# A change to a kernel

A Trainium2 kernel in Tile. Each change is traced through the code before it is run; then its result is given, and at the end why.

## The inputs

From the reference program:

~~~python
D_MODEL = 1024
BATCH = 1
SEQ = 2048
DEPTH = 2
N_A_LAYERS = DEPTH // 2
N_B_LAYERS = DEPTH - N_A_LAYERS
GLA_HEADS = 4
GLA_KEY_DIM = D_MODEL // 2
GLA_VAL_DIM = D_MODEL
GLA_HEAD_K = GLA_KEY_DIM // GLA_HEADS
GLA_HEAD_V = GLA_VAL_DIM // GLA_HEADS
GLA_GATE_RANK = 16
GLA_GATE_NORMALIZER = 16.0
GLA_CHUNK = 64
GLA_SPLITS = [GLA_KEY_DIM, 2 * GLA_KEY_DIM, 2 * GLA_KEY_DIM + GLA_VAL_DIM, 2 * GLA_KEY_DIM + 2 * GLA_VAL_DIM]
GLA_IN_DIM = 2 * GLA_KEY_DIM + 2 * GLA_VAL_DIM + GLA_GATE_RANK
SB_HEADS = 16
SB_HEAD_DIM = D_MODEL // SB_HEADS
SB_WIDTH = SB_HEADS * SB_HEAD_DIM
SB_QBLOCK = 128
RMS_EPS = 1e-6
kernel_name = 'yoco_gla_stickbreaking_adaln'
_first_inputs = setup_inputs
_narrow_inputs = setup_inputs
~~~

The reference program's inputs, by name, type and shape:

~~~text
x: float32 [1, 2048, 1024]
c: float32 [1, 1024]
norm_gain: float32 [2, 1024]
w_ada: float32 [2, 1024, 3072]
b_ada: float32 [2, 3072]
gla_w_in: float32 [1, 1024, 3088]
gla_w_gk2: float32 [1, 16, 512]
gla_b_gk: float32 [1, 512]
gla_o_gain: float32 [1, 256]
gla_w_out: float32 [1, 1024, 1024]
kv_gain: float32 [1024]
kv_w_ada: float32 [1024, 2048]
kv_b_ada: float32 [2048]
w_kv: float32 [1024, 2048]
sb_w_in: float32 [1, 1024, 2048]
sb_w_out: float32 [1, 1024, 1024]
final_gain: float32 [1024]
~~~

## The kernel

This version passes the check below.

~~~python
from contextlib import ExitStack, nullcontext
import numpy as np
import concourse.bass as bass
import concourse.tile as tile
from concourse import mybir
from concourse._compat import with_exitstack
F32 = mybir.dt.float32
F32R = mybir.dt.float32r
AF = mybir.ActivationFunctionType
ALU = mybir.AluOpType
PSUM = bass.MemoryType.PSUM
DRAM = bass.MemoryType.DRAM
P = 128
D = 1024
KT = D // P
SEQ = 2048
TG = 512
NG = SEQ // TG
GH = 4
GV = 256
SBP = 8
EPS = 1e-6
GAINS = (("norm_gain", 16), ("kv_gain", 8), ("final_gain", 8), ("o_gain", 2))
VECS = GAINS + (("c", 8), ("b_ada", 48), ("kv_b_ada", 16), ("b_gk", 4))
GN = 16.0
QS = 128.0 ** -0.5
SCALE_B = 64.0 ** -0.5
@with_exitstack
def yoco_kernel(ctx: ExitStack, tc: tile.TileContext, I: dict, O: dict):
    nc = tc.nc
    cpool = ctx.enter_context(tc.tile_pool(name="cpool", bufs=1))
    act = ctx.enter_context(tc.tile_pool(name="act", bufs=12))
    wraw = ctx.enter_context(tc.tile_pool(name="wraw", bufs=3))
    wsp = ctx.enter_context(tc.tile_pool(name="wsp", bufs=10))
    m4 = ctx.enter_context(tc.tile_pool(name="m4", bufs=14))
    m2 = ctx.enter_context(tc.tile_pool(name="m2", bufs=22))
    pl = ctx.enter_context(tc.tile_pool(name="pl", bufs=4, space=PSUM))
    pz = ctx.enter_context(tc.tile_pool(name="pz", bufs=2, space=PSUM))
    pw = ctx.enter_context(tc.tile_pool(name="pw", bufs=2, space=PSUM))
    po = pl
    dram = ctx.enter_context(tc.tile_pool(name="dram", bufs=1, space=DRAM))
    def t2(name, dt=F32):
        return m2.tile([P, TG], dt, tag="m2", name=name)
    def t4(name, shape, dt=F32):
        return m4.tile(shape, dt, tag="m4", name=name)
    def tact(name):
        return act.tile([P, 2, TG], F32R, tag="act", name=name)
    def bank(pool, name):
        return pool.tile([P, 512], F32, tag=pool.name, name=name)
    PE, ACT, DVE = mybir.EngineType.PE, mybir.EngineType.Activation, mybir.EngineType.DVE
    ctx.enter_context(tc.manual_schedule(engines={PE}))
    ident = cpool.tile([P, P], F32, tag="ident", name="ident")
    nc.gpsimd.memset(ident, 1.0)
    nc.gpsimd.affine_select(ident, ident, pattern=[[-1, P]], compare_op=ALU.is_equal,
                            fill=0.0, base=0, channel_multiplier=1)
    mean_d = cpool.tile([P, P], F32, tag="mean_d", name="mean_d")
    nc.vector.memset(mean_d, 1.0 / D)
    mean_v = cpool.tile([P, P], F32, tag="mean_v", name="mean_v")
    nc.vector.memset(mean_v, 1.0 / GV)
    ones = cpool.tile([P, 1], F32, tag="ones", name="ones")
    nc.vector.memset(ones, 1.0)
    epsc = cpool.tile([P, 1], F32, tag="epsc", name="epsc")
    nc.vector.memset(epsc, EPS)
    vecs = cpool.tile([P, sum(n for _, n in VECS)], F32, tag="vecs", name="vecs")
    nc.sync.dma_start(vecs, I["vecs"])
    off, V = 0, {}
    for name, n in VECS:
        V[name] = vecs[:, off:off + n]
        off += n
    gains = vecs[:, 0:sum(n for _, n in GAINS)]
    nc.vector.tensor_scalar(gains, gains, -0.5, None, op0=ALU.mult)
    c_col, b_ada, norm_gain = V["c"], V["b_ada"], V["norm_gain"]
    kv_b_ada, kv_gain, final_gain = V["kv_b_ada"], V["kv_gain"], V["final_gain"]
    b_gk, o_gain = V["b_gk"], V["o_gain"]
    s_col = cpool.tile([P, KT], F32, tag="s_col", name="s_col")
    nc.scalar.activation(s_col, c_col, AF.Sigmoid)
    nc.vector.tensor_tensor(s_col, s_col, c_col, op=ALU.mult)
    mods = {}
    def load_half(name, src, hf):
        raw = wraw.tile([P, 4, 256], F32, tag="wraw", name=f"wr_{name}_{hf}")
        nc.sync.dma_start(raw, src[:, 4 * hf:4 * hf + 4, :])
        hi = wsp.tile([P, 4, 256], F32R, tag="wsp", name=f"wh_{name}_{hf}")
        lo = wsp.tile([P, 4, 256], F32R, tag="wsp", name=f"wl_{name}_{hf}")
        return raw, hi, lo
    def load_split(name, src):
        out = []
        for hf in range(2):
            raw, hi, lo = load_half(name, src, hf)
            nc.scalar.activation(hi, raw, AF.Copy)
            nc.vector.tensor_tensor(lo, raw, hi.bitcast(F32), op=ALU.subtract)
            out += [(hi[:, j], lo[:, j]) for j in range(4)]
        return out
    def load_scaled(name, src, out, a):
        for hf in range(2):
            raw, hi, lo = load_half(name, src, hf)
            out += [(hi[:, j], lo[:, j]) for j in range(4)]
            for j in range(4):
                kt = 4 * hf + j
                s = a[:, kt:kt + 1]
                with relaxed(100):
                    nc.scalar.activation(hi[:, j], raw[:, j], AF.Copy, scale=s)
                    nc.vector.scalar_tensor_tensor(lo[:, j], raw[:, j], s, hi[:, j].bitcast(F32),
                                                 op0=ALU.mult, op1=ALU.subtract)
                yield
    def mm3(out, w, blk, x, order=range(KT), first=True, last=True):
        end = len(order) - 1
        for i, kt in enumerate(order):
            hi, lo = w[kt]
            hi = hi[:, blk * P:(blk + 1) * P]
            lo = lo[:, blk * P:(blk + 1) * P]
            nc.tensor.matmul(out, hi, x[kt][0], start=first and i == 0, stop=False)
            nc.tensor.matmul(out, hi, x[kt][1], start=False, stop=False)
            nc.tensor.matmul(out, lo, x[kt][0], start=False, stop=last and i == end)
            yield
    def urgent():
        return tc.high_priority(offset=1000)
    def relaxed(n):
        return tc.high_priority(offset=-n) if n else nullcontext()
    def result(gen):
        while True:
            try:
                next(gen)
            except StopIteration as e:
                return e.value
    def run(gen):
        for _ in gen:
            pass
    def chain(*gens):
        for x in gens:
            yield from x
    def pause(n):
        for _ in range(n):
            yield
    def weave(main, *sides):
        for i, _ in enumerate(main):
            for gen, start, every in sides:
                if i >= start and (i - start) % every == 0:
                    next(gen, None)
    class Sumsq:
        def __init__(self, name, n=TG, later=0):
            self.name, self.n, self.acc = name, n, t2(f"ss_{name}")[:, 0:n]
            self.count, self.later = 0, later
        def add(self, x):
            i, self.count = self.count, self.count + 1
            with relaxed(self.later):
                if i == 0:
                    nc.scalar.activation(self.acc, x, AF.Square)
                else:
                    s = t2(f"sq_{self.name}_{i}")[:, 0:self.n]
                    nc.scalar.activation(s, x, AF.Square)
                    nc.vector.tensor_tensor(self.acc, self.acc, s, op=ALU.add)
    def sumsq_steps(name, xs, later=0):
        ss = Sumsq(name, later=later)
        for x in xs:
            ss.add(x)
            yield
        return ss.acc
    def rstd(name, sq, mean, n=TG):
        ms = bank(po, f"ms_{name}")[:, 0:n]
        sq = sq if isinstance(sq, list) else [sq]
        for i, x in enumerate(sq):
            nc.tensor.matmul(ms, mean, x, start=i == 0, stop=i == len(sq) - 1)
        r = t2(f"r_{name}")[:, 0:n]
        q = t2(f"rq_{name}")[:, 0:n]
        nc.scalar.activation(r, ms, AF.Ln, bias=epsc)
        nc.scalar.activation(r, r, AF.Exp, scale=-0.5)
        nc.scalar.activation(q, r, AF.Square)
        nc.vector.scalar_tensor_tensor(q, ms, epsc, q, op0=ALU.add, op1=ALU.mult)
        nc.vector.scalar_tensor_tensor(r, q, -3.0, r, op0=ALU.add, op1=ALU.mult)
        return r
    def split(hi, lo, src):
        nc.scalar.activation(hi, src, AF.Copy)
        nc.vector.tensor_tensor(lo, src, hi.bitcast(F32), op=ALU.subtract)
        return hi, lo
    def ada_rows(name, w, j, pool):
        acc = t4(f"aa_{name}_{j}", [P, D])
        for kt in range(KT):
            raw = pool.tile([P, D], F32, tag=pool.name, name=f"wa_{name}_{j}_{kt}")
            nc.sync.dma_start(raw, w[kt * P:(kt + 1) * P, j * D:(j + 1) * D])
            s = s_col[:, kt:kt + 1]
            if kt == 0:
                nc.vector.tensor_scalar(acc, raw, s, None, op0=ALU.mult)
            else:
                nc.vector.scalar_tensor_tensor(acc, raw, s, acc, op0=ALU.mult, op1=ALU.add)
            yield
        return acc
    def ada_sum(pc, acc):
        for f in range(8):
            nc.tensor.matmul(pc[:, f:f + 1], acc[:, f * P:(f + 1) * P], ones, start=True, stop=True)
    def new_cond(name, n):
        mods[name] = cpool.tile([P, 8 * n], F32, tag=f"cond_{name}", name=f"cond_{name}")
        return mods[name]
    def ada(name, w, b, j0, n):
        cond = new_cond(name, n)
        for j in range(n):
            acc = yield from ada_rows(name, w, j0 + j, wraw)
            for _ in range(3):
                yield
            pc = bank(po, f"pc_{name}_{j}")
            ada_sum(pc, acc)
            nc.vector.tensor_tensor(cond[:, 8 * j:8 * j + 8], pc[:, 0:8],
                                    b[:, 8 * (j0 + j):8 * (j0 + j) + 8], op=ALU.add)
            yield
    def modulation(name, gain, cond):
        a = cpool.tile([P, KT], F32, tag=f"a_{name}", name=f"a_{name}")
        nc.vector.scalar_tensor_tensor(a, cond[:, 8:16], 1.0, gain, op0=ALU.add, op1=ALU.mult)
        return a, cond[:, 0:8]
    x1_d = [dram.tile([P, KT, TG], F32, tag=f"x1_{g}", name=f"x1_{g}") for g in range(NG)]
    xn_d = [dram.tile([P, KT, 2, TG], F32, tag=f"xn_{g}", name=f"xn_{g}") for g in range(NG)]
    og_d = [dram.tile([P, SBP, TG], F32, tag=f"og_{g}", name=f"og_{g}") for g in range(NG)]
    def load_x(g, i, name="x"):
        t = t4(f"{name}_{g}_{i}", [P, 2, TG])
        nc.sync.dma_start(t, I["x"][g][:, 2 * i:2 * i + 2, :])
        return [t[:, 0], t[:, 1]]
    def normed_in(T):
        r = rstd(f"x{T.g}", T.ss, mean_d)
        yield
        yield
        for i in range(4):
            xs = load_x(T.g, i, "xx")
            for j in range(2):
                modulate(T, 2 * i + j, xs[j], r)
                yield
    def new_h(g, kt):
        name = f"h_{g}_{kt}"
        return tact(name) if kt < 4 else t4(name, [P, 2, TG], F32R)
    def modulate(T, kt, src, r):
        a, b = mods["l0m"]
        h = new_h(T.g, kt)
        xn = t2(f"xn_{T.g}_{kt}")
        nc.vector.tensor_tensor(xn, src, r, op=ALU.mult)
        nc.scalar.activation(xn, xn, AF.Identity, bias=b[:, kt:kt + 1], scale=a[:, kt:kt + 1])
        T.hs.append(split(h[:, 0], h[:, 1], xn))
    def start():
        T = start_group(0)
        w = I["w_ada"][0]
        rows = [ada_rows("l0", w, j, act) for j in range(2)]
        xs, sq = [], []
        for i in range(4):
            xs += load_x(0, i)
            for kt in (2 * i, 2 * i + 1):
                sq.append(t2(f"sq_x0_{kt}"))
                nc.scalar.activation(sq[kt], xs[kt], AF.Square)
        for _ in range(6):
            next(rows[0])
        r = rstd("x0", sq, mean_d)
        cond, pcs = new_cond("l0", 2), []
        for j in range(2):
            acc = result(rows[j])
            if j:
                gate_weights()
                ahead.append(next(blocks))
            pcs.append(bank(po, f"pc_l0_{j}"))
            ada_sum(pcs[j], acc)
        for j in range(2):
            cols = slice(8 * j, 8 * j + 8)
            nc.vector.tensor_tensor(cond[:, cols], pcs[j][:, 0:8], b_ada[:, cols], op=ALU.add)
        a, b = mods["l0m"] = modulation("l0", norm_gain[:, 0:8], cond)
        def scaled(kt):
            h = new_h(0, kt)
            xn = t2(f"xn_0_{kt}")
            nc.vector.scalar_tensor_tensor(xn, xs[kt], a[:, kt:kt + 1], r, op0=ALU.mult, op1=ALU.mult)
            nc.scalar.activation(h[:, 0], xn, AF.Identity, bias=b[:, kt:kt + 1])
            return h, xn
        ready = [scaled(0)]
        for kt in range(KT):
            if kt + 1 < KT:
                ready.append(scaled(kt + 1))
            h, xn = ready[kt]
            nc.vector.scalar_tensor_tensor(h[:, 1], xn, b[:, kt:kt + 1], h[:, 0].bitcast(F32),
                                           op0=ALU.add, op1=ALU.subtract)
            T.hs.append((h[:, 0], h[:, 1]))
        return T
    masks = cpool.tile([P, 2, TG], mybir.dt.bfloat16, tag="masks", name="masks")
    nc.gpsimd.memset(masks, 1.0)
    nc.gpsimd.memset(masks[:, 0].rearrange("p (c t) -> p c t", t=64)[:, :, 0:1], 0.0)
    nc.gpsimd.memset(masks[:, 1].rearrange("p (c t) -> p c t", t=128)[:, :, 0:1], 0.0)
    states = [t4(f"state{i}", [P, GH, GV]) for i in range(2)]
    nc.gpsimd.memset(states[0], 0.0)
    lrw = cpool.tile([P, KT, 32], F32R, tag="lrw", name="lrw")
    gk2 = cpool.tile([96, 512], F32R, tag="gk2", name="gk2")
    def gate_weights():
        raw = m2.tile([P, KT, 16], F32, tag="m2", name="lrw_raw")
        nc.sync.dma_start(raw, I["w_lr"])
        raw2 = m2.tile([96, 512], F32, tag="m2", name="gk2_raw")
        nc.sync.dma_start(raw2, I["w_gk2"])
        with urgent():
            nc.scalar.activation(lrw[:, :, 0:16], raw, AF.Copy)
            nc.vector.tensor_tensor(lrw[:, :, 16:32], raw, lrw[:, :, 0:16].bitcast(F32), op=ALU.subtract)
            nc.scalar.activation(gk2, raw2, AF.Copy)
            nc.vector.tensor_tensor(gk2[64:96], raw2[64:96], gk2[64:96].bitcast(F32), op=ALU.subtract)
    def gate_low_rank(T):
        pr = bank(po, f"plr_{T.g}")
        for kt in range(KT):
            nc.tensor.matmul(pr[0:32], lrw[:, kt], T.hs[kt][0], start=kt == 0, stop=False)
            nc.tensor.matmul(pr[0:32], lrw[:, kt], T.hs[kt][1], start=False, stop=kt == KT - 1)
            yield
        T.lr = t2(f"lr_{T.g}", F32R)
        with urgent():
            hi, lo, again = T.lr[0:32], T.lr[32:64], T.lr[64:96]
            nc.scalar.activation(hi, pr[0:32], AF.Copy)
            nc.scalar.activation(again, pr[0:32], AF.Copy)
            nc.vector.tensor_tensor(lo, pr[0:32], hi.bitcast(F32), op=ALU.subtract)
    def gate(T, h):
        n = f"{T.g}_{h}"
        u = bank(po, f"u_{n}")
        nc.tensor.matmul(u, gk2[:, h * P:(h + 1) * P], T.lr[0:96], start=True, stop=True)
        bg = b_gk[:, h:h + 1]
        gk = t2(f"gk_{n}")
        e = t2(f"e_{n}")
        nc.vector.tensor_scalar(gk, u, bg, 0.0, op0=ALU.add, op1=ALU.min)
        nc.scalar.activation(e, u, AF.Abs, bias=bg)
        nc.scalar.activation(e, e, AF.Exp, scale=-1.0)
        nc.scalar.activation(e, e, AF.Ln, bias=1.0)
        nc.vector.tensor_tensor(gk, gk, e, op=ALU.subtract)
        b64 = e
        b128 = t2(f"b128_{n}")
        b64c = b64.rearrange("p (c t) -> p c t", t=64)
        b128c = b128.rearrange("p (c t) -> p c t", t=128)
        nc.vector.tensor_tensor_scan(b64, masks[:, 0], gk, 0.0, ALU.mult, ALU.add)
        nc.vector.tensor_tensor_scan(b128, masks[:, 1], gk, 0.0, ALU.mult, ALU.add)
        bl = m2.tile([P, 8], F32, tag="bl", name=f"bl_{n}", bufs=2)
        nc.vector.tensor_scalar(bl[:, 0:4], b128c[:, :, 127], 1.0 / GN, None, op0=ALU.mult)
        nc.vector.tensor_scalar(bl[:, 4:8], b64c[:, 0::2, 63], 1.0 / GN, None, op0=ALU.mult)
        G = Piece()
        G.ke, G.kf, G.kn, G.qe, G.qf = gk, t2(f"kf_{n}"), t2(f"kn_{n}"), b64, b128
        nc.scalar.activation(G.ke, b64, AF.Exp, scale=-1.0 / GN)
        for s in range(4):
            nc.scalar.activation(G.kf[:, s * P:(s + 1) * P], b128[:, s * P:(s + 1) * P], AF.Exp,
                                 bias=bl[:, s:s + 1], scale=-1.0 / GN)
            nc.scalar.activation(G.kn[:, s * 64:(s + 1) * 64], b64c[:, 2 * s, :], AF.Exp,
                                 bias=bl[:, 4 + s:5 + s], scale=-1.0 / GN)
        nc.scalar.activation(G.qe, b64, AF.Exp, scale=1.0 / GN)
        nc.scalar.activation(G.qf, b128, AF.Exp, scale=1.0 / GN)
        G.dec = m2.tile([P, 4], F32, tag="dec", name=f"dec_{n}", bufs=3)
        nc.scalar.activation(G.dec, bl[:, 0:4], AF.Exp)
        T.G[h] = G
    def qkv(T, h):
        n = f"{T.g}_{h}"
        wv = next_weight()
        v = t4(f"v_{n}", [P, 4, GV])
        for half in range(2):
            pv = bank(pl, f"pv_{n}_{half}")
            steps = [(kt, s) for s in range(2) for kt in range(KT)]
            if T.g == h == half == 0:
                steps.sort()
            for i, (kt, s) in enumerate(steps):
                o = pv[:, s * GV:(s + 1) * GV]
                hi, lo = wv[kt]
                t0 = (2 * half + s) * P
                xh, xl = T.hs[kt][0][:, t0:t0 + P], T.hs[kt][1][:, t0:t0 + P]
                nc.tensor.matmul(o, xh, hi, start=i == 0, stop=False)
                nc.tensor.matmul(o, xh, lo, start=False, stop=False)
                nc.tensor.matmul(o, xl, hi, start=False, stop=i == len(steps) - 1)
                if i % 2:
                    yield
            with urgent():
                nc.scalar.activation(v[:, 2 * half:2 * half + 2], pv, AF.Copy)
        wkq = next_weight()
        G = T.G[h]
        G.v = v
        pk = bank(pl, f"pk_{n}")
        yield from mm3(pk, wkq, 0, T.hs)
        with urgent():
            nc.vector.tensor_tensor(G.ke, pk, G.ke, op=ALU.mult)
            kn = G.kn[:, 0:256].rearrange("p (c t) -> p c t", t=64)
            nc.vector.tensor_tensor(kn, pk.rearrange("p (c t) -> p c t", t=64)[:, 0::2, :], kn, op=ALU.mult)
            nc.vector.tensor_tensor(G.kf, pk, G.kf, op=ALU.mult)
        pq = bank(pl, f"pq_{n}")
        yield from mm3(pq, wkq, 1, T.hs)
        with urgent():
            nc.vector.scalar_tensor_tensor(G.qe, pq, QS, G.qe, op0=ALU.mult, op1=ALU.mult)
            nc.vector.scalar_tensor_tensor(G.qf, pq, QS, G.qf, op0=ALU.mult, op1=ALU.mult)
    def gla(T, h):
        n = f"{T.g}_{h}"
        G = T.G.pop(h)
        psc = bank(pw, f"psc_{n}")
        for s in range(4):
            c0 = s * P
            nc.tensor.matmul(psc[:, c0:c0 + P], G.ke[:, c0:c0 + P], G.qe[:, c0:c0 + P], start=True, stop=True)
            nc.tensor.matmul(psc[0:64, c0 + 64:c0 + P], G.kn[:, s * 64:(s + 1) * 64],
                             G.qe[:, c0 + 64:c0 + P], start=True, stop=True)
            yield
        sc = t2(f"sc_{n}")
        with urgent():
            nc.scalar.activation(sc, psc, AF.Copy)
        sc3 = sc.rearrange("p (c t) -> p c t", t=P)
        nc.gpsimd.affine_select(sc3, sc3, pattern=[[0, 4], [1, P]], compare_op=ALU.is_ge,
                                fill=0.0, base=0, channel_multiplier=-1)
        pkt = bank(pw, f"pkt_{n}")
        for s in range(4):
            nc.tensor.transpose(pkt[:, s * P:(s + 1) * P], G.kf[:, s * P:(s + 1) * P], ident)
        kft = t2(f"kft_{n}")
        with urgent():
            nc.vector.tensor_copy(kft, pkt)
        for _ in range(6):
            yield
        pos = [bank(pz, f"po_{n}_{v2}") for v2 in range(2)]
        old, new = states[T.g % 2][:, h], states[(T.g + 1) % 2][:, h]
        part = t4(f"st_{n}", [P, 3, GV])
        st = [old] + [part[:, i] for i in range(3)] + [new]
        for s in range(4):
            cols = slice(s * P, (s + 1) * P)
            for v2 in range(2):
                nc.tensor.matmul(pos[v2][:, cols], G.v[:, s, v2 * P:(v2 + 1) * P], sc[:, cols],
                                 start=s == 0, stop=False)
            if s % 2 == 0:
                pst = bank(pw, f"pst_{n}_{s}")
            inc = [pst[:, i * GV:(i + 1) * GV] for i in range(2)]
            nc.tensor.matmul(inc[s % 2], kft[:, cols], G.v[:, s], start=True, stop=True)
            if s % 2:
                with urgent():
                    for i in range(2):
                        j = s - 1 + i
                        nc.vector.scalar_tensor_tensor(st[j + 1], st[j], G.dec[:, j:j + 1], inc[i],
                                                       op0=ALU.mult, op1=ALU.add)
            yield
        for _ in range(8):
            yield
        for s in range(4):
            cols = slice(s * P, (s + 1) * P)
            for v2 in range(2):
                nc.tensor.matmul(pos[v2][:, cols], st[s][:, v2 * P:(v2 + 1) * P], G.qf[:, cols],
                                 start=False, stop=s == 3)
            yield
        with urgent():
            ss = result(sumsq_steps(f"o{n}", pos))
        for _ in range(5):
            yield
        r = rstd(f"o{n}", ss, mean_v)
        on = t4(f"on_{n}", [P, 2, TG])
        for v2 in range(2):
            nc.vector.scalar_tensor_tensor(on[:, v2], pos[v2], o_gain[:, v2:v2 + 1], r,
                                           op0=ALU.mult, op1=ALU.mult)
        T.on[h] = on
        yield
    def out_gate(T, h):
        n = f"{T.g}_{h}"
        wg = next_weight()
        for v2 in range(2):
            pg = bank(pl, f"pg_{n}_{v2}")
            yield from mm3(pg, wg, v2, T.hs)
            sg = t2(f"sg_{n}_{v2}")
            nc.scalar.activation(sg, pg, AF.Sigmoid)
            nc.vector.tensor_tensor(sg, pg, sg, op=ALU.mult)
            T.sg[h, v2] = sg
    def gated(T, h):
        on = T.on.pop(h)
        for v2 in range(2):
            sg = T.sg.pop((h, v2))
            nc.vector.tensor_tensor(sg, on[:, v2], sg, op=ALU.mult)
            og = tact(f"og_{T.g}_{h}_{v2}")
            T.og.append(split(og[:, 0], og[:, 1], sg))
    def out_proj(T):
        g = T.g
        gt = mods["g0"]
        T.x1 = []
        for fp in range(4):
            w = next_weight()
            x1 = t4(f"x1_{g}_{fp}", [P, 2, TG])
            nc.sync.dma_start(x1, I["x"][g][:, 2 * fp:2 * fp + 2, :])
            py = [bank(pl, f"py_{g}_{2 * fp + j}") for j in range(2)]
            for hf in range(2) if fp == 0 else ():
                for j in range(2):
                    yield from mm3(py[j], w, j, T.og, range(4 * hf, 4 * hf + 4), hf == 0, hf == 1)
            for j in range(2):
                f = 2 * fp + j
                if fp:
                    yield from mm3(py[j], w, j, T.og)
                with relaxed(100):
                    nc.vector.scalar_tensor_tensor(x1[:, j], py[j], gt[:, f:f + 1], x1[:, j],
                                                 op0=ALU.mult, op1=ALU.add)
                T.x1.append(x1[:, j])
            nc.sync.dma_start(x1_d[g][:, 2 * fp:2 * fp + 2, :], x1)
    def normed_out(T):
        g = T.g
        ss = yield from sumsq_steps(f"y{g}", T.x1, 100)
        for _ in range(10):
            yield
        r = rstd(f"y{g}", ss, mean_d)
        for f in range(KT):
            nc.vector.tensor_tensor(T.x1[f], T.x1[f], r, op=ALU.mult)
            xn = tact(f"x1n_{g}_{f}")
            split(xn[:, 0], xn[:, 1], T.x1[f])
            nc.sync.dma_start(xn_d[g][:, f], xn.bitcast(F32))
            yield
    class Piece:
        pass
    def start_group(g):
        T = Piece()
        T.g, T.hs, T.G, T.on, T.sg, T.og = g, [], {}, {}, {}, []
        return T
    def squares_in(T):
        T.ss = yield from sumsq_steps(f"x{T.g}", (x for i in range(4) for x in load_x(T.g, i)))
    def call(f, *a):
        f(*a)
        yield
    def weight_blocks():
        for g in range(NG):
            seq = [("v", 0), ("kq", 0), ("v", 1), ("kq", 1), ("v", 2), ("kq", 2), ("g", 0),
                   ("v", 3), ("kq", 3), ("g", 1), ("g", 2), ("g", 3)] + [("out0", i) for i in range(4)]
            for kind, i in seq:
                yield load_split(f"{kind}{g}_{i}", I["w_" + kind][i])
    blocks = weight_blocks()
    ahead = []
    def next_weight():
        if not ahead:
            ahead.append(next(blocks))
        w = ahead.pop()
        n = next(blocks, None)
        if n is not None:
            ahead.append(n)
        return w
    sides = []
    def spawn(gen, delay=0, every=1):
        sides.append([gen, delay, every])
        return gen
    def play(main):
        for _ in main:
            for f in list(sides):
                if f[1] > 0:
                    f[1] -= 1
                else:
                    f[1] = f[2] - 1
                    try:
                        next(f[0])
                    except StopIteration:
                        sides.remove(f)
    def heads(T):
        for h in range(GH):
            while T.ready <= h:
                yield
            yield from gla(T, h)
    def gates(T):
        for h in range(GH):
            while h not in T.on or (h, 1) not in T.sg:
                yield
            gated(T, h)
            yield
    def is_ready(T):
        T.ready += 1
        yield
    biases = cpool.tile([P, 4 * SBP], F32, tag="biases", name="biases")
    def bias_sums(i):
        which, m = (("w_kv", "kvm"), ("w_qg", "l1m"))[i]
        b = mods[m][1]
        def total(p, acc):
            pb = bank(po, f"pb_{i}_{p}")[:, 0:2 * P]
            for j in range(2):
                nc.tensor.transpose(pb[:, j * P:(j + 1) * P], acc[:, j * P:(j + 1) * P], ident)
            at = 4 * p + 2 * i
            nc.vector.tensor_reduce(biases[:, at:at + 2], pb.rearrange("p (j t) -> p j t", j=2),
                                    axis=mybir.AxisListType.X, op=ALU.add)
        def load(p, hf):
            raw = wsp.tile([P, 4, 256], F32R, tag="wsp", name=f"wb_{i}_{p}_{hf}").bitcast(F32)
            nc.sync.dma_start(raw, I[which][p][:, 4 * hf:4 * hf + 4, :])
            return raw
        seq = [(p, hf) for p in range(SBP) for hf in range(2)]
        raw, before = load(*seq[0]), None
        for n, (p, hf) in enumerate(seq):
            yield
            if hf == 0:
                acc = t2(f"bs_{i}_{p}")[:, 0:2 * P]
            with relaxed(200):
                for j in range(4):
                    kt = 4 * hf + j
                    s = b[:, kt:kt + 1]
                    if kt == 0:
                        nc.vector.tensor_scalar(acc, raw[:, j], s, None, op0=ALU.mult)
                    else:
                        nc.vector.scalar_tensor_tensor(acc, raw[:, j], s, acc, op0=ALU.mult, op1=ALU.add)
            if hf == 0 and before:
                total(*before)
            before = p, acc
            if n + 1 < len(seq):
                raw = load(*seq[n + 1])
        yield
        total(*before)
    def layer0():
        with tc.manual_schedule(engines={PE, ACT, DVE, mybir.EngineType.SP}):
            T = start()
        after = iter(())
        slow = ada("g0", I["w_ada"][0], b_ada, 2, 1)
        for g in range(NG):
            T.ready = 0
            first = qkv(T, 0)
            for _ in gate_low_rank(T):
                if g == 0:
                    next(first)
            spawn(slow, 1, 9)
            spawn(call(gate, T, 0), 3)
            spawn(after, 10, 2)
            extra = spawn(bias_sums(g - 2), 10, 12) if g > 1 else iter(())
            mix, gat = spawn(heads(T)), spawn(gates(T))
            N = start_group(g + 1) if g + 1 < NG else None
            for h, g_h in ((0, ()), (1, ()), (2, (0,)), (3, (1, 2, 3))):
                if h + 1 < GH:
                    spawn(call(gate, T, h + 1), 14)
                yield from first if h == 0 else qkv(T, h)
                spawn(is_ready(T), 6)
                for i in g_h:
                    if i == 2 and N:
                        spawn(squares_in(N), 8, 1)
                    yield from out_gate(T, i)
            run(mix)
            run(gat)
            into = normed_in(N) if N else prepare_pair(0)
            spawn(into, 2, 4 if N else 3)
            yield from out_proj(T)
            run(into)
            run(slow)
            run(extra)
            after = normed_out(T)
            if g == 0:
                slow = ada("kv", I["kv_w_ada"], kv_b_ada, 0, 2)
            if g == 1:
                mods["kvm"] = modulation("kv", kv_gain, mods["kv"])
                slow = ada("l1", I["w_ada"][1], b_ada[:, 24:48], 0, 3)
            if g == 2:
                mods["l1m"] = modulation("l1", norm_gain[:, 8:16], mods["l1"])
                mods["g1"] = mods["l1"][:, 16:24]
            T = N
        last.append(after)
    A, B = slice(0, 64), slice(64, 128)
    def new_weights(p):
        W = Piece()
        W.w = {}
        return W
    def pair_weights(p, W, i):
        which, m = (("w_kv", "kvm"), ("w_qg", "l1m"))[i]
        W.w[which] = []
        return load_scaled(f"{which}{p}", I[which][p], W.w[which], mods[m][0])
    def pair_bias(p, i):
        at = 4 * p + 2 * i
        return biases[:, at:at + 1], biases[:, at + 1:at + 2]
    LIN_STEPS = 4 * KT + 1
    def pair_linear(p, g, W, Ls):
        L = Piece()
        prev = Ls[g - 1] if g else None
        Ls.append(L)
        xs = []
        for kt in range(KT):
            x = tact(f"xb_{p}_{g}_{kt}")
            nc.sync.dma_start(x.bitcast(F32), xn_d[g][:, kt])
            xs.append((x[:, 0], x[:, 1]))
        n = f"{p}_{g}"
        pv = bank(pl, f"lv_{n}")
        yield from mm3(pv, W.w["w_kv"], 1, xs)
        bk, bv = pair_bias(p, 0)
        vt = t2(f"vt_{n}")
        nc.scalar.activation(vt, pv, AF.Identity, bias=bv)
        L.last = m2.tile([P, 1], F32, tag="vlast", name=f"vl_{n}", bufs=2)
        nc.gpsimd.tensor_copy(L.last, vt[:, TG - 1:TG])
        dv = t2(f"dv_{n}")
        nc.vector.tensor_tensor(dv[:, 1:], vt[:, 0:TG - 1], vt[:, 1:], op=ALU.subtract)
        if prev is None:
            nc.gpsimd.tensor_scalar(dv[:, 0:1], vt[:, 0:1], -1.0, None, op0=ALU.mult)
        else:
            nc.gpsimd.tensor_tensor(dv[:, 0:1], prev.last, vt[:, 0:1], op=ALU.subtract)
        pk = bank(pl, f"lk_{n}")
        yield from mm3(pk, W.w["w_kv"], 0, xs)
        L.k = t4(f"k_{n}", [P, 2, TG], F32R)
        nc.scalar.activation(L.k[A, 0], pk[A], AF.Identity, bias=bk[A])
        nc.scalar.activation(L.k[B, 1], pk[B], AF.Identity, bias=bk[B])
        nc.vector.scalar_tensor_tensor(L.k[B, 0], pk[A], bk[A], L.k[A, 0].bitcast(F32),
                                       op0=ALU.add, op1=ALU.subtract)
        nc.vector.scalar_tensor_tensor(L.k[A, 1], pk[B], bk[B], L.k[B, 1].bitcast(F32),
                                       op0=ALU.add, op1=ALU.subtract)
        pq = bank(pl, f"lq_{n}")
        yield from mm3(pq, W.w["w_qg"], 0, xs)
        bq, bgt = pair_bias(p, 1)
        L.q = t4(f"q_{n}", [P, 2, TG], F32R)
        L.ql = [t2(f"ql{h}_{n}", F32R) for h in range(2)]
        nc.scalar.activation(L.q[A, 0], pq[A], AF.Identity, bias=bq[A])
        nc.scalar.activation(L.q[B, 1], pq[B], AF.Identity, bias=bq[B])
        nc.vector.scalar_tensor_tensor(L.ql[0][A], pq[A], bq[A], L.q[A, 0].bitcast(F32),
                                       op0=ALU.add, op1=ALU.subtract)
        nc.vector.scalar_tensor_tensor(L.ql[1][B], pq[B], bq[B], L.q[B, 1].bitcast(F32),
                                       op0=ALU.add, op1=ALU.subtract)
        for x in (L.q[:, 0], L.q[:, 1]), L.ql:
            nc.sync.dma_start(x[0][B].bitcast(F32), x[0][A].bitcast(F32))
            nc.sync.dma_start(x[1][A].bitcast(F32), x[1][B].bitcast(F32))
        pg = bank(pl, f"lg_{n}")
        for i, _ in enumerate(mm3(pg, W.w["w_qg"], 1, xs)):
            yield
            if i == 5:
                pd = bank(pl, f"pd_{n}")
                for s in range(4):
                    nc.tensor.transpose(pd[:, s * P:(s + 1) * P], dv[:, s * P:(s + 1) * P], ident)
                L.v = t4(f"v2_{n}", [P, 4, 2, 2, 64], F32R)
                pd4 = pd.rearrange("p (s h d) -> p s h d", s=4, h=2)
                nc.scalar.activation(L.v[:, :, :, 0], pd4, AF.Copy)
                nc.vector.tensor_tensor(L.v[:, :, :, 1], pd4, L.v[:, :, :, 0].bitcast(F32), op=ALU.subtract)
        L.g = t2(f"g_{n}")
        nc.scalar.activation(L.g, pg, AF.Sigmoid, bias=bgt)
        nc.vector.scalar_tensor_tensor(L.g, pg, bgt, L.g, op0=ALU.add, op1=ALU.mult)
    class Unit:
        def __init__(self, p, g, h, c, Ls, before):
            self.p, self.g, self.h, self.c = p, g, h, c
            self.Ls, self.before = Ls, before
            self.diag = c == g
            self.n = f"{p}_{g}_{h}_{c}"
            self.S, self.split = [], []
        def scores(self, tb):
            L, h, diag = self.Ls[self.g], self.h, self.diag
            k = self.Ls[self.c].k
            w = (tb + 1) * P if diag else TG
            tcol = slice(tb * P, (tb + 1) * P)
            z = bank(pz, f"z_{self.n}_{tb}")[:, 0:w]
            nc.tensor.matmul(z, L.q[:, h, tcol], k[:, h, 0:w], start=True, stop=False)
            nc.tensor.matmul(z, L.ql[h][:, tcol], k[:, h, 0:w], start=False, stop=True)
            s_ = t2(f"S_{self.n}_{tb}")
            s = s_[:, 0:w]
            nc.scalar.activation(s, z, AF.Sigmoid, scale=-SCALE_B)
            if diag:
                nc.gpsimd.affine_select(s[:, w - P:], s[:, w - P:], pattern=[[-1, P]],
                                        compare_op=ALU.is_gt, fill=1.0, base=0, channel_multiplier=1)
            nc.vector.tensor_tensor_scan(s[:, ::-1], s[:, ::-1], s[:, ::-1],
                                       1.0 if diag else self.before.S[tb][:, 0:1], ALU.mult, ALU.min)
            self.S.append(s_)
        def turn(self, sb):
            t0 = sb if self.diag else 0
            pt = bank(pw, f"pt_{self.n}_{sb}")
            for tb in range(t0, 4):
                nc.tensor.transpose(pt[:, tb * P:(tb + 1) * P], self.S[tb][:, sb * P:(sb + 1) * P], ident)
            hi = t2(f"sh_{self.n}_{sb}", F32R)[:, t0 * P:]
            lo = t2(f"sl_{self.n}_{sb}", F32R)[:, t0 * P:]
            nc.scalar.activation(hi, pt[:, t0 * P:], AF.Copy, bias=-1.0)
            nc.vector.scalar_tensor_tensor(lo, pt[:, t0 * P:], -1.0, hi.bitcast(F32),
                                           op0=ALU.add, op1=ALU.subtract)
            self.split.append((hi, lo))
        def values(self, sb):
            if self.diag and sb == 0:
                self.o = bank(po, f"o_{self.n}")
            elif sb == 0:
                self.o = self.before.o
            t0 = sb if self.diag else 0
            o = self.o[:, t0 * P:]
            v = self.Ls[self.c].v[:, sb, self.h].rearrange("p a d -> p (a d)")
            hi, lo = self.split[sb]
            nc.tensor.matmul(o, v, hi, start=self.diag and sb == 0, stop=False)
            nc.tensor.matmul(o, v, lo, start=False, stop=self.c == 0 and sb == 3)
            if self.c == 0 and sb == 3:
                self.finish()
        def finish(self):
            p, g, h = self.p, self.g, self.h
            L = self.Ls[g]
            mine = slice(64 * h, 64 * h + 64)
            other = slice(64 - 64 * h, 128 - 64 * h)
            if h == 0:
                L.o = t2(f"oB_{p}_{g}")
            tmp = t2(f"ot_{p}_{g}_{h}")
            nc.scalar.activation(tmp[mine], self.o[other], AF.Copy)
            nc.vector.tensor_tensor(L.o[mine], self.o[mine], tmp[mine], op=ALU.add)
            if h == 1:
                nc.vector.tensor_tensor(L.o, L.o, L.g, op=ALU.mult)
                if p < SBP - 1:
                    nc.sync.dma_start(og_d[g][:, p], L.o)
                else:
                    last_ogs[g][p] = split(t2(f"ogh_{g}", F32R), t2(f"ogl_{g}", F32R), L.o)
    FINAL_STEPS = 8 * KT
    last_ogs = {g: {} for g in range(NG)}
    def final_inputs(g):
        for i in range(SBP - 1):
            name = f"ogs_{g}_{i}"
            og = tact(name) if g % 2 == 0 or i < 5 else t4(name, [P, 2, TG], F32R)
            raw = og[:, 1].bitcast(F32)
            nc.sync.dma_start(raw, og_d[g][:, i, :])
            with relaxed(50):
                last_ogs[g][i] = split(og[:, 0], og[:, 1], raw)
            yield
    def final(g, t0=0, n=TG):
        gt = mods["g1"]
        cols = slice(t0, t0 + n)
        ogs = [tuple(x[:, cols] for x in last_ogs[g][i]) for i in range(SBP)]
        name = f"{g}_{t0}"
        x2s = []
        ss = Sumsq(f"f{name}", n)
        ahead = [load_split(f"f{name}_0", I["w_out1"][0])]
        for fp in range(4):
            w = ahead.pop()
            if fp < 3:
                ahead.append(load_split(f"f{name}_{fp + 1}", I["w_out1"][fp + 1]))
            x2 = t4(f"x2_{name}_{fp}", [P, 2, TG])[:, :, 0:n]
            nc.sync.dma_start(x2, x1_d[g][:, 2 * fp:2 * fp + 2, cols])
            pys = [bank(pl, f"pf_{name}_{2 * fp + j}")[:, 0:n] for j in range(2)]
            for hf in range(2):
                for j in range(2):
                    yield from mm3(pys[j], w, j, ogs, range(4 * hf, 4 * hf + 4), hf == 0, hf == 1)
            for j in range(2):
                f = 2 * fp + j
                with relaxed(100):
                    nc.vector.scalar_tensor_tensor(x2[:, j], pys[j], gt[:, f:f + 1], x2[:, j],
                                                   op0=ALU.mult, op1=ALU.add)
                x2s.append(x2[:, j])
                ss.add(x2[:, j])
        r = rstd(f"f{name}", ss.acc, mean_d, n)
        for f in range(KT):
            with relaxed(400):
                nc.vector.scalar_tensor_tensor(x2s[f], x2s[f], final_gain[:, f:f + 1], r,
                                               op0=ALU.mult, op1=ALU.mult)
            nc.sync.dma_start(O["y"][g][:, f, cols], x2s[f])
    LAG_T, LAG_V = 5, 2
    AHEAD = (0.1, 0.0, 0.15, 0.6)
    Ws = {}
    def prepare_pair(p):
        Ws[p] = new_weights(p)
        for i in range(2):
            yield from pair_weights(p, Ws[p], i)
    def layer1(after):
        Ls = {p: [] for p in range(SBP)}
        weave(pair_linear(0, 0, Ws[0], Ls[0]), (after, 0, 2))
        turns, values = [], []
        def final_all():
            seq = [final(g) for g in range(NG - 1)]
            seq += [final(NG - 1, i * TG // 2, TG // 2) for i in range(2)]
            for i, gen in enumerate(seq):
                ahead = final_inputs(i + 1) if i + 1 < NG else iter(())
                if i == 0:
                    yield from final_inputs(0)
                for j in range(FINAL_STEPS):
                    next(gen)
                    if i and j == (8 if i < 4 else 14):
                        run(seq[i - 1])
                    if j >= 32 and j % 4 == 0:
                        next(ahead, None)
                    yield
                run(ahead)
            run(seq[-1])
        finals = final_all()
        def step(gens, at):
            for f in gens:
                gen, n, f0, f1 = f[:4]
                want = min(n, int(n * (at - f0) / (f1 - f0) + 1e-6))
                while f[4] < want:
                    next(gen, None)
                    f[4] += 1
        def projections():
            for p in range(SBP):
                for g in range(NG):
                    side, start, every = iter(()), 0, 2
                    if g == 0:
                        if p == 0:
                            continue
                        side = pair_weights(p, Ws[p], 1)
                    elif g == NG - 1 and p + 1 < SBP:
                        Ws[p + 1] = new_weights(p + 1)
                        side, start = pair_weights(p + 1, Ws[p + 1], 0), LIN_STEPS // 2
                    for i, _ in enumerate(pair_linear(p, g, Ws[p], Ls[p])):
                        if i >= start and (i - start) % every == 0:
                            next(side, None)
                        yield
                    run(side)
                    yield
        stream = projections()
        made = [0]
        def project(n):
            while made[0] < n and next(stream, 0) is None:
                made[0] += 1
        for p in range(SBP):
            for g in range(NG):
                units = []
                for h in range(2):
                    before = None
                    for c in range(g, -1, -1):
                        before = Unit(p, g, h, c, Ls[p], before)
                        units.append(before)
                fill = [[after, 26, 0, 1, 0]] if p == 0 and g < 2 else []
                if p == SBP - 1 and g + 1 == NG:
                    fill.append([finals, FINAL_STEPS + SBP - 1, 0, 1.0, 0])
                n0, n1 = made[0], int(LIN_STEPS * (NG * p + g + 1 + AHEAD[g]))
                steps = [(u, j) for u in units for j in range(4)]
                def go(at):
                    step(fill, at)
                    project(n0 + int(at * (n1 - n0) + 1e-6))
                for i, (u, j) in enumerate(steps):
                    u.scores(j)
                    turns.append((u, j))
                    go((i + 0.7) / len(steps))
                    if len(values) > LAG_V:
                        v = values.pop(0)
                        v[0].values(v[1])
                    go((i + 1) / len(steps))
                    if len(turns) > LAG_T:
                        t = turns.pop(0)
                        t[0].turn(t[1])
                        values.append(t)
                project(LIN_STEPS * (NG * p + g + 1))
                for f in fill:
                    if f[0] is not finals and (f[0] is not after or g):
                        run(f[0])
        while turns or values:
            for _ in range(3):
                next(finals)
            if turns:
                t = turns.pop(0)
                t[0].turn(t[1])
                values.append(t)
            for _ in range(3):
                next(finals)
            if len(values) > (LAG_V if turns else 0):
                v = values.pop(0)
                v[0].values(v[1])
        run(finals)
    last = []
    play(layer0())
    layer1(last[0])
def _col(a):
    a = np.asarray(a).reshape(-1)
    return np.ascontiguousarray(a.reshape(-1, P).T)
def _blocks(w, n):
    w = np.asarray(w)
    return np.ascontiguousarray(w.reshape(KT, P, w.shape[1] // n, n).transpose(2, 1, 0, 3))
def _pair(a, b, n=P):
    return np.ascontiguousarray(np.concatenate([_blocks(a, n), _blocks(b, n)], axis=3))
def layout(inp):
    inp = {k: np.asarray(v) for k, v in inp.items()}
    wi = inp["gla_w_in"][0]
    kd = 512
    return {
        "x": np.ascontiguousarray(inp["x"][0].reshape(NG, TG, KT, P).transpose(0, 3, 2, 1)),
        "vecs": np.concatenate([_col(inp[{"b_gk": "gla_b_gk", "o_gain": "gla_o_gain"}.get(name, name)])
                                for name, _ in VECS], axis=1),
        "w_ada": inp["w_ada"],
        "kv_w_ada": inp["kv_w_ada"],
        "w_kq": _pair(wi[:, kd:2 * kd], wi[:, 0:kd]),
        "w_v": _blocks(wi[:, 2 * kd:2 * kd + D], 256),
        "w_g": _blocks(wi[:, 2 * kd + D:2 * kd + 2 * D], 256),
        "w_lr": _blocks(wi[:, 2 * kd + 2 * D:], 16)[0],
        "w_gk2": np.tile(inp["gla_w_gk2"][0], (6, 1)),
        "w_out0": _blocks(inp["gla_w_out"][0], 256),
        "w_kv": _pair(inp["w_kv"][:, :D], inp["w_kv"][:, D:]),
        "w_qg": _pair(inp["sb_w_in"][0][:, :D], inp["sb_w_in"][0][:, D:]),
        "w_out1": _blocks(inp["sb_w_out"][0], 256),
    }
def kernel(**inputs):
    import concourse.bacc as _bacc
    from concourse.bass_utils import run_bass_kernel_spmd as _run
    nc = _bacc.Bacc("TRN2", target_bir_lowering=False, num_devices=1)
    arrays, I = {}, {}
    for name, a in layout(inputs).items():
        arrays[f"in_{name}_dram"] = a = np.ascontiguousarray(a)
        I[name] = nc.dram_tensor(f"in_{name}_dram", a.shape, mybir.dt.from_np(a.dtype), kind="ExternalInput").ap()
    O = {"y": nc.dram_tensor("out_y_dram", (NG, P, KT, TG), F32, kind="ExternalOutput").ap()}
    with tile.TileContext(nc) as tc:
        yoco_kernel(tc, I, O)
    r = _run(nc, [arrays], core_ids=[0])
    y = r.results[0]["out_y_dram"]
    return np.ascontiguousarray(y.transpose(0, 3, 2, 1).reshape(1, SEQ, D))
~~~

## The check

Each version is built for the chip and then run in the instruction-level simulator with its race detector on. The run must end, and the outputs must be finite and agree with the reference within bounds. A version can fail by a data race, a semaphore race, a deadlock, NaN or inf, wrong values, a read of memory that it has not written, or a refusal by the build. The simulator fills memory that was never written with NaN and refuses most reads of bytes that still belong to an earlier tile. Tile gives a tile its slot at its first write; tiles of one tag take their slots in the order in which the code first writes them, while other ready work may be reordered; a deadlock over slots is found when the kernel is built.

## Change 1, to the kernel above

~~~diff
--- before.py
+++ after.py
@@ -1,3 +1,4 @@
+import itertools
 from contextlib import ExitStack, nullcontext
 import numpy as np
 import concourse.bass as bass
@@ -270,6 +271,7 @@
             nc.vector.scalar_tensor_tensor(h[:, 1], xn, b[:, kt:kt + 1], h[:, 0].bitcast(F32),
                                            op0=ALU.add, op1=ALU.subtract)
             T.hs.append((h[:, 0], h[:, 1]))
+        ahead.append(next(blocks))
         return T
     masks = cpool.tile([P, 2, TG], mybir.dt.bfloat16, tag="masks", name="masks")
     nc.gpsimd.memset(masks, 1.0)
@@ -506,10 +508,9 @@
     def next_weight():
         if not ahead:
             ahead.append(next(blocks))
-        w = ahead.pop()
-        n = next(blocks, None)
-        if n is not None:
-            ahead.append(n)
+        w = ahead.pop(0)
+        if not ahead:
+            ahead.extend(itertools.islice(blocks, 1))
         return w
     sides = []
     def spawn(gen, delay=0, every=1):
@@ -545,22 +546,23 @@
         which, m = (("w_kv", "kvm"), ("w_qg", "l1m"))[i]
         b = mods[m][1]
         def total(p, acc):
-            pb = bank(po, f"pb_{i}_{p}")[:, 0:2 * P]
-            for j in range(2):
+            pb = bank(po, f"pb_{i}_{p}")
+            for j in range(4):
                 nc.tensor.transpose(pb[:, j * P:(j + 1) * P], acc[:, j * P:(j + 1) * P], ident)
-            at = 4 * p + 2 * i
-            nc.vector.tensor_reduce(biases[:, at:at + 2], pb.rearrange("p (j t) -> p j t", j=2),
+            out = biases.rearrange("p (n i j) -> p n i j", i=2, j=2)[:, p:p + 2, i]
+            nc.vector.tensor_reduce(out, pb.rearrange("p (n j t) -> p n j t", n=2, j=2),
                                     axis=mybir.AxisListType.X, op=ALU.add)
         def load(p, hf):
             raw = wsp.tile([P, 4, 256], F32R, tag="wsp", name=f"wb_{i}_{p}_{hf}").bitcast(F32)
             nc.sync.dma_start(raw, I[which][p][:, 4 * hf:4 * hf + 4, :])
             return raw
         seq = [(p, hf) for p in range(SBP) for hf in range(2)]
-        raw, before = load(*seq[0]), None
+        raw, accs = load(*seq[0]), []
         for n, (p, hf) in enumerate(seq):
             yield
-            if hf == 0:
-                acc = t2(f"bs_{i}_{p}")[:, 0:2 * P]
+            if p % 2 == hf == 0:
+                accs.append((p, t2(f"bs_{i}_{p}")))
+            acc = accs[-1][1][:, p % 2 * 256:p % 2 * 256 + 256]
             with relaxed(200):
                 for j in range(4):
                     kt = 4 * hf + j
@@ -569,13 +571,13 @@
                         nc.vector.tensor_scalar(acc, raw[:, j], s, None, op0=ALU.mult)
                     else:
                         nc.vector.scalar_tensor_tensor(acc, raw[:, j], s, acc, op0=ALU.mult, op1=ALU.add)
-            if hf == 0 and before:
-                total(*before)
-            before = p, acc
             if n + 1 < len(seq):
                 raw = load(*seq[n + 1])
+            if len(accs) > 2:
+                total(*accs.pop(0))
         yield
-        total(*before)
+        for x in accs:
+            total(*x)
     def layer0():
         with tc.manual_schedule(engines={PE, ACT, DVE, mybir.EngineType.SP}):
             T = start()
@@ -590,7 +592,7 @@
             spawn(slow, 1, 9)
             spawn(call(gate, T, 0), 3)
             spawn(after, 10, 2)
-            extra = spawn(bias_sums(g - 2), 10, 12) if g > 1 else iter(())
+            extra = spawn(bias_sums(g - 2), 60, 11) if g > 1 else iter(())
             mix, gat = spawn(heads(T)), spawn(gates(T))
             N = start_group(g + 1) if g + 1 < NG else None
             for h, g_h in ((0, ()), (1, ()), (2, (0,)), (3, (1, 2, 3))):
~~~

### Trace

1. The hunks.
- `import itertools`: no buffers.
- `start()`: a second `ahead.append(next(blocks))`; four more `wsp` tiles and two `wraw` tiles, written inside the manual schedule of PE, ACT, DVE and SP.
- `next_weight`: `pop(0)`, refill only when `ahead` is empty; order and count of `wsp` tiles.
- `total`: a full `pl` bank, four transposes, a strided output into `biases`.
- `bias_sums` loop: one `m2` tile per two values of `p`, `total` delayed, moved after the `load`.
- `spawn(bias_sums(g - 2), 60, 11)`: timing against `mods`, `wsp`, `m2`, `prepare_pair(0)`.

2. Weight order. `start()` now leaves `ahead = [v0, kq0]`. First `next_weight`: `pop(0)` gives v0, `ahead = [kq0]`, no refill. Second call: gives kq0, refill v1. From there each call pops the single entry and loads the next, as before. At the last block, `islice(blocks, 1)` yields nothing and `ahead` stays empty; 64 calls consume 64 blocks. The sequence is unchanged.

3. Slots at the start. `wsp` has 10 slots; v0 and kq0 hold 8. Before the change kq0 was loaded by the first `next(first)`, just after the first two `plr` matmuls; now it is loaded a few instructions earlier. Does the manual order create a cycle? On SP the kq0 DMAs need `wraw` slots (3): v0 used two, kq0 hf0 takes the third, hf1 takes the slot freed when `activation(hi, raw)` and `tensor_tensor(lo, ...)` of v0 hf0 have run, and those stand earlier in ACT and DVE program order. `ada_rows` in `start()` uses `act`, not `wraw`. Neighbours on ACT are `scaled` activations before and the `T.lr` copies after; neither needs anything from the other side. No cycle forms.

4. New `acc` and `total`. `p % 2 == hf == 0` is true for n = 0, 4, 8, 12, giving tiles for p = 0, 2, 4, 6. For p = 0, `acc` is columns 0:256; for p = 1, columns 256:512. Each half is first written at `kt == 0` by `tensor_scalar`, then accumulated. At n = 8 `accs` reaches 3 and `total(0, ...)` runs on a tile finished at n = 3; at n = 12 `total(2, ...)`; after the last `yield`, p = 4 and 6. All 512 columns are written before the transposes read them. Four fp32 transposes fill the 2 KiB bank, each writing its own 128 columns once with nothing accumulating, the form used for `pkt`; the Trainium skill, page "PSUM — Partial Sum Buffer", says four transposes packed into one bank are fine since nothing accumulates.

5. Indices of `biases`. The view `p (n i j)` puts element (n, i, j) at column 4n + 2i + j. `pair_bias` reads `4 * p + 2 * i` and the next column. `pb` as `(n j t)` puts block index 2n + j: blocks 0, 1 are columns 0:256 (pair p), blocks 2, 3 are pair p + 1. Output `[P, 2, 2]` with steps 4 and 1, input `[P, 2, 2, 128]` reduced over X. The values land where `pair_bias` looks; DVE reads PSUM, writes SBUF, which is legal.

6. Timing of the side. Main yields per group g ≥ 2: `qkv` gives 8 + 8 + 8 + 8 = 32, four of them 128; `out_gate` 16, four of them 64; `out_proj` 4 × 16 = 64; total 256. With delay 60 and every 11, `next` call k comes at tick 61 + 11(k − 1). The generator has 17 yields, so call 18 at tick 248 finishes it. Before the change call 18 came at tick 215. `mods["kvm"]` is set after g = 1 and `mods["l1m"]` after g = 2, before the first call reads `b`. `biases` is complete before `run(extra)` returns and before `layer1` reads it.

7. `wsp` count. Each `raw` of `bias_sums` is loaded at call k and consumed at call k + 1, so one slot is held from tick 61 to tick 237 (call 17 does n = 15, no load). In steady state `next_weight` keeps 8, plus one is 9. For g = 2 (`into` is `normed_in`) that fits, now stretched into `out_proj`. For g = 3, `into = prepare_pair(0)` is spawned with delay 2, every 3, at tick 192, so its calls come at ticks 195, 198, and so on. Each call handles one `j`; a new `load_half` (2 `wsp` tiles) is first written at calls 1, 5, 9, 13: ticks 195, 207, 219, 231. These tiles stay live into `layer1`.

8. Running g = 3's `out_proj`. fp 0 (tick 193): W0 in use, W1 loaded: 8. Bias raw: 9. Tick 195: `hi` then `lo` of pair weights: 11 requested. The eleventh waits for a release. The bias raw loaded at tick 193 (call 13) is read by DVE at tick 204; W0 is released after PE matmuls through tick 208. Before the change, call 16 at tick 191 loaded a raw held to tick 203, so the same 11 stood there. Only PE is manually ordered here, and W0's matmuls need `T.og` and `pl` banks, not `wsp`; slots free up. W0's hf 0 tiles free after tick 200.

9. Later ticks, new against old. Queue of first writes on `wsp`: W0, W1, raw13, pairA(2), raw14 (204), pairB(2) (207), W2(4) (209), raw15 (215), pairC (219), W3(4) (225), raw16 (226), pairD (231). For W2 to be fully resident: live earlier tiles are W1 (4, releasable by PE independently), pairA, pairB (4); raws release on DVE alone. W2 needs 4 + 4 = 8 ≤ 10. W3 at its turn: pairs A to C hold 6, W3 4: 10, once W2 and raw15 are gone; raw15's reads need only `acc` and `b`. raw16 then waits for a W3 tile to free, at the fp 3 matmuls (ticks 241 onward). Those need only W3, `T.og` and banks `py`. Does PE wait on raw16 before them? `total(4)` and `total(6)` are issued at tick 248, in the middle of fp 3: after `mm3(py[0])` (ticks 241 to 248) and before `mm3(py[1])`. `total(6)` transposes read the tile whose last half needs raw16 (n = 15). W3's tiles are read by both `py[0]` and `py[1]`, so none frees until `py[1]` runs, which sits behind `total(6)` in the manual PE order.

10. Checking the count in step 9. At that point held: pairA, B, C (6, released only in `layer1`), W3 (4) = 10. raw16 has no slot. Tick alignment: call 18 runs after main yield 248; fp 3 starts at yield 241, `py[0]` covers 241 to 248, `py[1]` starts at 249. If W3's last tile were allocated after raw16 the cycle would be the same in reverse, but order of first writes puts W3 (loaded at fp 2's `next_weight`, before yield 225) ahead of raw16 (after yield 226). PairC at 219 precedes W3. The cycle: raw16 waits for W3's release, which waits for `py[1]`, which waits behind the transposes of `total(6)`, which wait for raw16.

11. Weighing. Indices, ordering and start-up close cleanly. The `wsp` cycle in g = 3 rests on exact tick counts, with `total(6)` ahead of `py[1]` by a one-tick margin in either direction up to tick 256; any placement before `py[1]`'s kt = 3 matmuls keeps it. The forecast is a slot deadlock found at build.

Verdict before the run: it deadlocks (chance of passing: 14 in 100).

### Result

The version deadlocked.

~~~text
DeadlockException: Deadlock detected!
Tile xb_0_0_4_8086 (needed by I-8087, InstDMACopy from kernel.py::646) is waiting for a slot of tag 'act' of pool 'act' (bufs=12); all of that tag's slots are held by og_3_0_0_7171, og_3_0_1_7175, og_3_1_0_7526, og_3_1_1_7530, og_3_2_0_7637, og_3_2_1_7641, og_3_3_0_7720, og_3_3_1_7724, xb_0_0_0_8078, xb_0_0_1_8080, xb_0_0_2_8082, xb_0_0_3_8084.
Tile wb_1_7_1_7946 (needed by I-7947, InstDMACopy from kernel.py::557) is waiting for a slot of tag 'wsp' of pool 'wsp' (bufs=10); all of that tag's slots are held by wh_out03_3_0_7920, wh_out03_3_1_7926, wh_w_kv0_0_7760, wh_w_kv0_1_7821, wh_w_qg0_0_7895, wl_out03_3_0_7921, wl_out03_3_1_7927, wl_w_kv0_0_7761, wl_w_kv0_1_7822, wl_w_qg0_0_7896.
Tile wr_w_qg1_0_9585 (needed by I-9586, InstDMACopy from kernel.py::82) is waiting for a slot of tag 'wraw' of pool 'wraw' (bufs=3); all of that tag's slots are held by wr_w_kv1_0_9275, wr_w_kv1_1_9420, wr_w_qg0_1_7965.
If the tiles on a line above must be live at the same time, raise bufs= for their tag or give some of them another tag.
  line 947, in kernel: with tile.TileContext(nc) as tc:
~~~

## Trying a fix

Steps 9 and 10 found it: raw16 is `wb_1_7_1`, refused by `wsp` (bufs=10) behind four `out03_3` tiles and six `w_kv0`/`w_qg0` tiles. The period 11 in `spawn(bias_sums(g - 2), 60, 11)` set it off; the last load must precede the pair tiles at tick 195.

~~~diff
--- before.py
+++ after.py
@@ -593,5 +593,5 @@
             spawn(call(gate, T, 0), 3)
             spawn(after, 10, 2)
-            extra = spawn(bias_sums(g - 2), 60, 11) if g > 1 else iter(())
+            extra = spawn(bias_sums(g - 2), 60, 8) if g > 1 else iter(())
             mix, gat = spawn(heads(T)), spawn(gates(T))
             N = start_group(g + 1) if g + 1 < NG else None
~~~

With period 8, call 16 loads the last bias tile at tick 181, call 17 reads it at 189 and call 18 issues both totals at 197. The pair tiles then find W0 and W1 with two slots left. New risks are two `pl` banks beside `py` in fp 0, and up to three sum tiles of `m2` among the late heads. Both are released by ACT or DVE without later PE work, so they weigh little. Chance of passing: 85 in 100.

The patched version passed the check.

The patched version passed; it was not run on a chip. The patch cures the fault and gives up the side's late finish: call 18 comes at tick 197, not 248. "must precede the pair tiles" is false: the failing run placed raw15 at tick 215; in that run the last raw is first written behind W3, which is loaded between yields 224 and 225, and it closes the cycle because `total(6)` comes before the kt = 3 matmuls of `py[1]` in fp 3. "Both are released by ACT or DVE" is false for the sum tiles: `nc.tensor.transpose` in `total` reads them last. "The period 11" did not set it off alone: with the original delay of 10 it would load the last raw at tick 176, so the delay of 60 has its part. Period 10 was not run.

## Why change 1 failed

The rule comes from the code: `bufs=10`, first writes in code order, and `manual_schedule(engines={PE})`. A tile that an instruction on PE needs, directly or through the result of another engine, cannot wait for a slot that a later instruction on PE frees.

The original `10, 12` loaded the last raw at yield 191, before any pair tile and before W3, so no transpose of `total` waited on W3's release.

The lines for `act` and `wraw` follow from this one: the `og_3` tiles are still to be read by the matmuls of fp 3, and `wr_w_qg0_1` waits for its own `wsp` tiles, which are queued behind `wb_1_7_1`.

On a chip. The build stops while the instructions are being ordered, so no program exists and nothing reaches a chip.

The trace in hindsight. Steps 9 and 10 decided it.

Step 10, "the cycle would be the same in reverse", is false: a raw ahead of W3's last tile gets a slot (6 + 3 + 1), DVE reads it without PE, and it frees.

Step 11, "one-tick margin in either direction up to tick 256", is false: W3's hf 0 tiles are last read at `py[1]`, kt = 3, yield 252, so the cycle holds through tick 251, three ticks past 248.

The result settles the doubt over tick counts. The patched version keeps the `start()`, `next_weight` and `total` edits, which supports steps 2 to 5.

To carry over. When the delay or period of a spawned generator changes, recount at which main yield each of its tiles is first written and sum the holders of that tag there. Then check whether an instruction on the manually ordered engine needs that tile, directly or through another engine's result, ahead of the instruction that frees a slot.
